# Two-part transformer stack with attention, expert routing and token mixing

A Trainium2 kernel in raw Bass, and a series of changes to it. Each change is traced through the code, then its result is given.

The kernel writes one program per engine inside a `Block` and orders the engines only with semaphores. The first part runs two layers of attention and routed experts on `x`, with weights streamed through the six-slot `ring`; the second part runs two more layers on the streams `y` and `x`. In each second-part layer the Vector engine normalises rows into `h2`, the Tensor engine transposes them through PSUM, the Scalar engine copies them to `hT2`, and the Tensor engine then projects section by section into `bank[n % 4]`, which the Scalar engine drains into `proj`. SP loads the section weights into three ring slots, the Pool queue loads the modulation rows, and much on-chip memory is reused between phases. Counts such as `h2T_mm`, `in_mm`, `proj`, `c_ss` and `y_mm` say when a bank or buffer may be read or refilled.

## The inputs

The reference program's inputs, by name, type and shape:

~~~text
x: float32 [1, 256, 1024]
c: float32 [1, 1024]
norm1_g: float32 [2, 1024]
norm2_g: float32 [2, 1024]
ada_w: float32 [2, 1024, 6144]
ada_b: float32 [2, 6144]
diff_w_in: float32 [1, 1024, 3072]
diff_w_out: float32 [1, 1024, 1024]
diff_lambda_q1: float32 [1, 64]
diff_lambda_k1: float32 [1, 64]
diff_lambda_q2: float32 [1, 64]
diff_lambda_k2: float32 [1, 64]
diff_subln_g: float32 [1, 128]
sb_w_in: float32 [1, 1024, 3072]
sb_w_out: float32 [1, 1024, 1024]
router_group_w: float32 [2, 1024, 4]
router_group_b: float32 [2, 4]
router_expert_w: float32 [2, 1024, 32]
router_expert_b: float32 [2, 4, 8]
expert_w_gate: float32 [2, 32, 1024, 512]
expert_w_up: float32 [2, 32, 1024, 512]
expert_w_down: float32 [2, 32, 512, 1024]
final_norm_g: float32 [1024]
c_2: float32 [1, 1024]
ctx_2: float32 [1, 256, 1024]
c_ctx_2: float32 [1024]
w_mod_2: float32 [2, 1024, 3072]
b_mod_2: float32 [2, 3072]
norm_g_2: float32 [2, 1024]
w_in_2: float32 [2, 1024, 2208]
w_fmix_2: float32 [2, 256, 256]
g_ln_g_2: float32 [2, 64]
g_ws_2: float32 [2, 4, 128, 128]
g_bs_2: float32 [2, 4, 128]
q_a_g_2: float32 [2, 256]
w_uq_2: float32 [2, 256, 768]
kv_a_g_2: float32 [2, 128]
w_ukv_2: float32 [2, 128, 1024]
q_norm_g_2: float32 [2, 96]
k_norm_g_2: float32 [2, 96]
w_out_2: float32 [2, 1024, 1024]
~~~

## The kernel

This version passes the check below. Parts that the changes do not touch are left out, as marked.

~~~python
from contextlib import ExitStack
import concourse.bass as bass
import numpy as np
from concourse import mybir
F32 = mybir.dt.float32
I32 = mybir.dt.int32
ALU = mybir.AluOpType
ACT = mybir.ActivationFunctionType
AX = mybir.AxisListType
P = 128
D = 1024
S = 256
TT = S // P
KT = D // P
HEADS_D = 8
HEADS_S = 16
HD = 64
NG, NE = 4, 8
NX = NG * NE
FH = 512
FK = FH // P
RING = 6
SLOT = KT * 512
UC = 6 * D // NX
NBIG = -1e30
A_HEADS, A_QK, A_NOPE, A_ROPE, A_V = 8, 96, 64, 32, 64
IN_W = 2208
WORK = 19200
EACH = dict(qkv_mm=12, qkv=12, proj_mm=4, oT=4, y_mm=4, hover_mm=1, hover=2, wsl_mm=1, wsl=1, cnt=1, gather_mm=NG + 1, hcur=2 * NG + 2,
# ... lines 30 to 36 left out
CONST_COLS = (("ident", P), ("suffix", P), ("minus", P), ("ones", P), ("before", P), ("iota", P), ("iota_over", P),
              ("dist0", P), ("dist1", S), ("strict", 3 * P), ("prio4", NG), ("prio8", NE))
CONST_W = sum(w for _, w in CONST_COLS)
# ... lines 40 to 45 left out
    def dist(q, k):
        return np.where(k // 64 <= q // 64, -np.abs(q - k), NBIG)
# ... lines 48 to 69 left out
    def __init__(self, eng, sem):
        self.eng, self.sem, self.n = eng, sem, 0
    def __call__(self, ins):
        self.n += 1
        ins.then_inc(self.sem, 1)
        self.eng.wait_ge(self.sem, self.n)
def build(nc, a, out):
    ctx = ExitStack()
    sb = lambda name, shape, dt=F32: ctx.enter_context(nc.sbuf_tensor(name, shape, dt))
    sems = {}
    def sem(name):
        if name not in sems:
            sems[name] = ctx.enter_context(nc.semaphore(name))
        return sems[name]
    with ctx:
        program(nc, a, out, sb, sem, ctx)
def program(nc, a, out, sb, sem, ctx):
# ... lines 87 to 93 left out
    psum = ctx.enter_context(nc.psum_tensor("psum", [P, 8, 512], F32))
    bank = [psum[:, i, :] for i in range(8)]
    mod = nc.dram_tensor("mod_scratch", (24, D), F32, kind="Internal").ap()
# ... lines 97 to 104 left out
        def __init__(self, start=0):
            self.at = start
        def __call__(self, *shape):
            n = int(np.prod(shape))
            v = work[:, self.at:self.at + n]
            self.at += n
            assert self.at <= WORK, self.at
            names = "abcd"[:len(shape)]
            if len(shape) == 1:
                return v
            return v.rearrange(f"p ({' '.join(names)}) -> p {' '.join(names)}", **dict(zip(names[1:], shape[1:])))
# ... lines 116 to 122 left out
    AB = 4
# ... lines 124 to 169 left out
        def __init__(self):
            self.at = 0
        def __call__(self, *shape):
            n = int(np.prod(shape))
            t = rt[:, self.at:self.at + n]
            self.at += n
            names = "abc"[:len(shape)]
            return t if len(shape) == 1 else t.rearrange(f"p ({' '.join(names)}) -> p {' '.join(names)}",
                                                         **dict(zip(names[1:], shape[1:])))
# ... lines 179 to 186 left out
    L_BASE = [0, 8 + 3 * NX]
    M_BASE = [8, 16 + 3 * NX]
    def slot(n):
        return n % RING
    def loaded(eng, n, g=None):
        eng.wait_ge(sem(f"loaded{slot(n)}"), 16 * (n // RING + 1) if g is None else (n // RING + 1) * 16 + g * 64)
    def free(n):
        return sem(f"used{slot(n)}")
    def wslot(n, rows_, cols):
        return ring[:, slot(n), :].rearrange("p (t n) -> p t n", t=rows_)[:, :, 0:cols] if cols else None
    block = ctx.enter_context(nc.Block())
    ST = 2 * TT
    SECTIONS = {"f": (0, 512), "gv": (512, 512), "gq": (1024, 512), "kv": (1536, 160), "a": (1696, 512)}
    ORDER = ("gq", "kv", "f", "gv", "a")
    tail = ring[:, 3:RING, :].rearrange("p r n -> p (r n)")
    t_at = [0]
    def cut2(*shape):
        n = int(np.prod(shape))
        t = tail[:, t_at[0]:t_at[0] + n]
        t_at[0] += n
        assert t_at[0] <= 3 * SLOT
        names = "abc"[:len(shape)]
        return t if len(shape) == 1 else t.rearrange(f"p ({' '.join(names)}) -> p {' '.join(names)}",
                                                     **dict(zip(names[1:], shape[1:])))
    y = cut2(TT, D)
    cst2 = cut2(CONST2_W)
# ... lines 213 to 231 left out
    FT = rows[:, 0, 0:512].rearrange("p (c s) -> p c s", c=2)
    wsT = rows[:, 1, 0:512].rearrange("p (h q) -> p h q", h=4)
    AT = rows[:, 2, :].rearrange("p (k c s) -> p k c s", k=2, c=2)
# ... lines 235 to 238 left out
    rope_c = C2["rope_cos"].rearrange("p (t e) -> p t e", t=TT)
    rope_s = C2["rope_sin"].rearrange("p (t e) -> p t e", t=TT)
    dft = [C2[n_].rearrange("p (t s) -> p t s", t=TT) for n_ in ("dft_cos", "dft_sin")]
    ss2, rs2 = small[:, 100:104], small[:, 104:108]
    ssc, rsc = small[:, 108:116], small[:, 116:124]
    ssh, rsh = ([small[:, at_ + 8 * k:at_ + 8 * k + 8] for k in range(2)] for at_ in (310, 326))
    bs = small[:, 140:144]
    bsr = small[0:4, 144:272]
    lm, lr = small[:, 272:288], small[:, 288:304]
    nm2, sm2, ri2 = small[:, 352:355], small[:, 356:360], small[:, 360:364]
    stream = lambda i: y[:, i, :] if i < TT else x[:, i - TT, :]
    def fills(l):
        return [(s_, i) for s_ in ORDER for i in range(ST) if l == 0 or i >= TT or s_ == "kv"]
    def fills_through(l, s_):
        return max(n for n, f in enumerate(fills(l)) if f[0] == s_) + 1
    def out_fills(l):
        return [(hf, i) for hf in range(2) for i in range(0 if l == 0 else TT, ST)]
    def weights2():
        r = []
        for l in range(2):
            r += [(l, s_, "in_mm", EACH["in_mm"] * l + fills_through(l, s_)) for s_ in ORDER]
            r += [(l, hf, "out_mm", EACH["out_mm"] * l + len(out_fills(l)) // 2 * (hf + 1)) for hf in range(2)]
        return r
    def units(l):
        return [(k, i) for i in range(ST) for k in range(2) if not (l and k and i < TT)]
    def attn(l):
        return [(s_, hd, qt) for s_ in range(l, 2) for hd in range(A_HEADS) for qt in range(TT)]
    def small_weights(eng, l, name):
        put = lambda dst, src, s_: eng.dma_start(dst, src).then_inc(sem(s_), 16)
        put(w_uq, a["w_uq_2"][l].rearrange("(c p) n -> p c n", p=P), name)
        put(w_ukv, a["w_ukv_2"][l], name)
        put(w_fm, a["w_fmix_2"][l].rearrange("(c p) n -> p c n", p=P), name)
        put(w_gs, a["g_ws_2"][l].rearrange("h p q -> p h q"), name)
        put(bsr, a["g_bs_2"][l], name)
        for t_, src in ((qa_g, "q_a_g_2"), (kva_g, "kv_a_g_2"), (qn_g, "q_norm_g_2"), (kn_g, "k_norm_g_2"),
                         (ln_g, "g_ln_g_2")):
            put(t_, a[src][l:l + 1, :].to_broadcast((P, a[src].shape[1])), name)
    def sp_second(sp):
        sp.wait_ge(sem("y_mm"), 8)
        sp.dma_start(y, a["ctx_2"][0].rearrange("(t p) d -> p t d", p=P)).then_inc(sem("y_in"), 16)
        for n, (l, what, _, _) in enumerate(weights2()):
            if n >= 3:
                _, _, s_, val = weights2()[n - 3]
                sp.wait_ge(sem(s_), val)
            if isinstance(what, str):
                c0, w = SECTIONS[what]
                src = a["w_in_2"][l][:, c0:c0 + w].rearrange("(p t) n -> p t n", t=KT)
            else:
                w = 512
                src = a["w_out_2"][l][:, what * 512:(what + 1) * 512].rearrange("(t p) n -> p t n", t=KT)
            sp.dma_start(ring[:, n % 3, 0:KT * w].rearrange("p (t n) -> p t n", t=KT), src).then_inc(sem(f"in2_{n % 3}"), 16)
            if n == 2:
                sp.dma_start(cst2, a["consts2"]).then_inc(sem("small_in"), 16)
                small_weights(sp, 0, "small_in")
        sp.wait_ge(sem("x_done"), 7)
        sp.dma_start(out[0].rearrange("(t p) d -> p t d", p=P), x[:]).then_inc(sem("out"), 16)
        sp.wait_ge(sem("out"), 16)
    def pool_second(pool):
        def get(dst, src, s_):
            pool.dma_start(dst, src).then_inc(sem(s_), 16)
        def row(k, l, r):
            n = 12 + k * 6 + l * 3 + r
            return mod[n:n + 1, :].to_broadcast((P, D))
        pool.wait_ge(sem("y_mm"), 8)
        for l in range(2):
            if l:
                pool.wait_ge(sem("f_out"), 2)
                pool.wait_ge(sem("g_out"), 1)
                small_weights(pool, 1, "pool_weights")
            get(rows[:, 0, :], row(0, l, 1), "rows2_in")
            get(rows[:, 1, :], row(0, l, 0), "rows2_in")
            get(rows[:, 2, :], a["norm_g_2"][l:l + 1, :].to_broadcast((P, D)), "rows2_in")
            if l:
                pool.wait_ge(sem("a_o"), 32)
            get(rows_y[:, 0, :], row(1, l, 1), "rows2_in")
            get(rows_y[:, 1, :], row(1, l, 0), "rows2_in")
            pool.wait_ge(sem("x_done"), 5 + l)
            get(rows[:, 3, :], row(0, l, 2), "gates2_in")
            get(rows[:, 4, :], row(1, l, 2), "gates2_in")
    def stream_rms(act, link, s_, l):
        if s_ == 0 and l == 0:
            act.wait_ge(sem("y_in"), 16)
        else:
            act.wait_ge(sem("x_done"), 5 + l)
        for i in range(TT * s_, TT * s_ + TT):
            link(nc.scalar.activation(h2[:, i, :], stream(i), ACT.Square, accum_out=ss2[:, i:i + 1]))
        part = slice(TT * s_, TT * s_ + TT)
        nc.scalar.activation(rs2[:, part], ss2[:, part], ACT.Sqrt, scale=1.0 / D, bias=small[:, 40:41]).then_inc(sem("rms"), 1)
    def stream_norm(dve, link, s_, l):
        V = nc.vector
        if s_ == 0:
            dve.wait_ge(sem("rows2_in"), 16 * 5 * (l + 1))
            link(V.scalar_tensor_tensor(rows_y[:, 0, :], rows_y[:, 0, :], 1.0, rows[:, 2, :], ALU.add, ALU.mult))
            link(V.scalar_tensor_tensor(rows[:, 0, :], rows[:, 0, :], 1.0, rows[:, 2, :], ALU.add, ALU.mult))
        dve.wait_ge(sem("rms"), 8 + s_ if l else 5 + 2 * s_)
        part = slice(TT * s_, TT * s_ + TT)
        link(V.reciprocal(rs2[:, part], rs2[:, part]))
        gain, shift = (rows[:, 0, :], rows[:, 1, :]) if s_ else (rows_y[:, 0, :], rows_y[:, 1, :])
        for i in range(TT * s_, TT * s_ + TT):
            link(V.scalar_tensor_tensor(h2[:, i, :], stream(i), rs2[:, i:i + 1], gain, ALU.mult, ALU.mult))
            V.tensor_tensor(h2[:, i, :], h2[:, i, :], shift, ALU.add).then_inc(sem("h2"), 1)
    def act_second(act, link, copy):
        def sqrt(dst, src, n, done):
            nc.scalar.activation(dst, src, ACT.Sqrt, scale=1.0 / n, bias=small[:, 40:41]).then_inc(sem(done), 1)
        for l in range(2):
            if l:
                stream_rms(act, link, 0, 1)
            stream_rms(act, link, 1, l)
            for t in range(KT):
                act.wait_ge(sem("h2T_mm"), EACH["h2T_mm"] * l + t + 1)
                copy(hT2[:, t, :], bank[t]).then_inc(sem("h2T"), 1)
            for n, (s_, i) in enumerate(fills(l)):
                act.wait_ge(sem("in_mm"), EACH["in_mm"] * l + n + 1)
                c0, w = SECTIONS[s_]
                src = bank[n % 4]
                half = w // 2
                if s_ == "a":
                    ins = nc.scalar.activation(proj[:, i, c0:c0 + w], src, ACT.Silu)
                elif s_ in ("f", "gq"):
                    lo = s_ == "gq"
                    link(nc.scalar.activation(proj[:, i, c0:c0 + half], src[:, 0:half], ACT.Silu if lo else ACT.Copy))
                    ins = nc.scalar.activation(proj[:, i, c0 + half:c0 + w], src[:, half:w], ACT.Copy if lo else ACT.Silu)
                else:
                    ins = copy(proj[:, i, c0:c0 + w], src[:, 0:w])
                ins.then_inc(sem("proj"), 1)
            act.wait_ge(sem("c_ss"), EACH["c_ss"] * l + 1)
            link(nc.scalar.activation(rsc[:, 0:4], ssc[:, 0:4], ACT.Sqrt, scale=1.0 / 256, bias=small[:, 40:41]))
            sqrt(rsc[:, 4:8], ssc[:, 4:8], P, "c_rms")
            act.wait_ge(sem("v_ss"), EACH["v_ss"] * l + 1)
            sqrt(lr, lr, HD, "v_rms")
            act.wait_ge(sem("c_mm"), EACH["c_mm"] * l + 1)
            for c in range(2):
                link(copy(cqT[:, c, :], bank[c]))
            copy(ckvT, bank[2]).then_inc(sem("cT"), 1)
            U = units(l)
            def take_unit(n):
                k, i = U[n]
                b = 2 * (n % 2)
                t_ = tok[n % 3]
                act.wait_ge(sem("u_mm"), EACH["u_mm"] * l + n + 1)
                if k:
                    ins = copy(t_.rearrange("p (b h) e -> p b (h e)", b=2), psum[:, b:b + 2, 0:384])
# ... lines 381 to 386 left out
            def unit_rms(n):
                act.wait_ge(sem("u_ss"), EACH["u_ss"] * l + n + 1)
                sqrt(rsh[n % 2], ssh[n % 2], A_QK, "u_rms")
# ... lines 390 to 412 left out
            A = attn(l)
            for k in range(len(A) + 2):
                if k < len(A):
                    nk = (2 + 2 * A[k][0]) * P
                    act.wait_ge(sem("a_max"), EACH["a_max"] * l + k + 1)
                    if k >= 4:
                        act.wait_ge(sem("a_o"), EACH["a_o"] * l + k - 3)
                    nc.scalar.activation(pe_[:, k % 3, 0:nk], bank[k % 3][:, 0:nk], ACT.Exp, bias=nm2[:, k % 3:k % 3 + 1],
                                         accum_out=sm2[:, k % 4:k % 4 + 1]).then_inc(sem("a_exp"), 1)
# ... lines 422 to 426 left out
                        sem("a_pT"), 1)
            for c in range(8):
                act.wait_ge(sem("mixT_mm"), EACH["mixT_mm"] * l + c + 1)
                lo = 0 if l == 0 else S
                copy(mixT[:, c, lo:2 * S], bank[c][:, lo:2 * S]).then_inc(sem("mixT"), 1)
    def dve_second(dve, link):
        V = nc.vector
        for l in range(2):
            if l:
                stream_norm(dve, link, 0, 1)
            stream_norm(dve, link, 1, l)
            dve.wait_ge(sem("h2"), EACH["h2"] * l + ST)
            dve.wait_ge(*((sem("pool_weights"), 128 + 160) if l else (sem("small_in"), 176)))
            dve.wait_ge(sem("proj"), EACH["proj"] * l + len(fills(l)))
            q0 = 0 if l == 0 else TT
            nq = ST - q0
            cq, ckv = proj[:, q0:, 1280:1536], proj[:, :, 1536:1664]
            sq = qT2.rearrange("p a b -> p (a b)")
            sq_q = sq[:, 0:nq * 256].rearrange("p (t n) -> p t n", t=nq)
            sq_k = sq[:, 1024:1536].rearrange("p (t n) -> p t n", t=ST)
            if l:
                link(V.memset(ssc[:, 0:TT], 0.0))
            link(V.tensor_tensor(sq_q, cq, cq, ALU.mult))
            link(V.tensor_reduce(ssc[:, q0:ST], sq_q, AX.X, ALU.add))
            link(V.tensor_tensor(sq_k, ckv, ckv, ALU.mult))
            V.tensor_reduce(ssc[:, 4:8], sq_k, AX.X, ALU.add).then_inc(sem("c_ss"), 1)
            gv = [proj[:, i, 768:1024].rearrange("p (h e) -> p h e", h=4) for i in range(q0, ST)]
            sq_v = [sq[:, 2048 + 256 * i:2304 + 256 * i].rearrange("p (h e) -> p h e", h=4) for i in range(nq)]
            if l:
                link(V.memset(lr, 1.0))
            for i, g_ in enumerate(gv):
                m_, r_ = lm[:, 4 * i:4 * i + 4], lr[:, 4 * i:4 * i + 4]
                link(V.tensor_reduce(m_, g_, AX.X, ALU.add))
                link(V.tensor_scalar(m_, m_, 1.0 / HD, None, ALU.mult))
                link(V.tensor_tensor(g_, g_, m_.unsqueeze(2).to_broadcast((P, 4, HD)), ALU.subtract))
                link(V.tensor_tensor(sq_v[i], g_, g_, ALU.mult))
                ins = V.tensor_reduce(r_, sq_v[i], AX.X, ALU.add)
                if i < nq - 1:
                    link(ins)
            ins.then_inc(sem("v_ss"), 1)
            dve.wait_ge(sem("c_rms"), EACH["c_rms"] * l + 1)
            link(V.reciprocal(rsc, rsc))
            for i in range(ST):
                if i >= q0:
                    link(V.scalar_tensor_tensor(proj[:, i, 1280:1536], proj[:, i, 1280:1536], rsc[:, i:i + 1], qa_g, ALU.mult, ALU.mult))
                V.scalar_tensor_tensor(proj[:, i, 1536:1664], proj[:, i, 1536:1664], rsc[:, 4 + i:5 + i], kva_g,
                                       ALU.mult, ALU.mult).then_inc(sem("c_n"), 1)
            dve.wait_ge(sem("v_rms"), EACH["v_rms"] * l + 1)
            link(V.reciprocal(lr, lr))
            for i, g_ in enumerate(gv):
                link(V.tensor_tensor(g_, g_, lr[:, 4 * i:4 * i + 4].unsqueeze(2).to_broadcast((P, 4, HD)), ALU.mult))
                V.tensor_tensor(g_, g_, ln_g.unsqueeze(1).to_broadcast((P, 4, HD)), ALU.mult).then_inc(sem("v_n"), 1)
            link(V.tensor_scalar(qn_g, qn_g, A_QK ** -0.5, None, ALU.mult))
            U = units(l)
            def unit_squares(n):
                dve.wait_ge(sem("tok"), EACH["tok"] * l + n + 1)
                link(V.tensor_tensor(sqr, tok[n % 3], tok[n % 3], ALU.mult))
                V.tensor_reduce(ssh[n % 2], sqr, AX.X, ALU.add).then_inc(sem("u_ss"), 1)
                dve.wait_ge(sem("u_ss"), EACH["u_ss"] * l + n + 1)
# ... lines 486 to 514 left out
            for s_ in range(l, 2):
                dve.wait_ge(sem("fm_mm"), EACH["fm_mm"] * l + s_ - l + 1)
                V.tensor_tensor(proj[:, 2 * s_:2 * s_ + 2, 0:256], bank[3].rearrange("p (t n) -> p t n", t=2),
                                proj[:, 2 * s_:2 * s_ + 2, 256:512], ALU.mult).then_inc(sem("f_out"), 1)
            dve.wait_ge(sem("sg_mm"), EACH["sg_mm"] * l + 1)
            for hd in range(4):
                u_ = proj[:, q0:, 512 + hd * HD:512 + (hd + 1) * HD]
                src = bank[6 + hd // 2][:, (hd % 2) * 256:(hd % 2) * 256 + nq * HD].rearrange("p (t e) -> p t e", t=nq)
                link(V.scalar_tensor_tensor(u_, src, bs[:, hd:hd + 1], u_, ALU.add, ALU.mult))
            V.tensor_tensor(proj[:, q0:, 512:768], proj[:, q0:, 512:768], proj[:, q0:, 1024:1280], ALU.mult).then_inc(
                sem("g_out"), 1)
            A = attn(l)
            for k in range(len(A) + 3):
                if k < len(A):
                    nk = (2 + 2 * A[k][0]) * P
                    dve.wait_ge(sem("a_s"), EACH["a_s"] * l + k + 1)
                    if k >= 3:
                        dve.wait_ge(sem("a_exp"), EACH["a_exp"] * l + k - 2)
                    V.tensor_reduce(nm2[:, k % 3:k % 3 + 1], bank[k % 3][:, 0:nk], AX.X, ALU.max, negate=True).then_inc(
                        sem("a_max"), 1)
                if k >= 3:
# ... lines 536 to 540 left out
                    V.scalar_tensor_tensor(g_, bank[5 + u % 2][:, 0:A_V], ri2[:, u % 4:u % 4 + 1], g_, ALU.mult, ALU.mult).then_inc(
                        sem("a_o"), 1)
                    dve.wait_ge(sem("a_o"), EACH["a_o"] * l + u + 1)
            tmp = qT2.rearrange("p a b -> p (a b)")[:, 2 * D:]
            F = out_fills(l)
            dve.wait_ge(sem("gates2_in"), 32 * (l + 1))
            for n, (hf, i) in enumerate(F):
# ... lines 548 to 551 left out
                    dve.wait_ge(sem("out_used"), EACH["out_used"] * l + n - 3)
                link(V.tensor_tensor(tmp[:, n % 4 * 512:n % 4 * 512 + 512], bank[n % 4], gate, ALU.mult))
                ins = V.tensor_tensor(dst, dst, tmp[:, n % 4 * 512:n % 4 * 512 + 512], ALU.add)
                if n < len(F) - 1:
                    ins.then_inc(sem("out_used"), 1)
            ins.then_inc(sem("x_done"), 1)
            dve.wait_ge(sem("x_done"), 6 + l)
    def pe_second(pe, mm):
        T = nc.tensor
        for l in range(2):
            q0 = 0 if l == 0 else TT
            nq = ST - q0
            pe.wait_ge(sem("h2"), EACH["h2"] * l + ST)
            for t in range(KT):
                for i in range(ST):
                    ins = T.transpose(bank[t][:, i * P:(i + 1) * P], h2[:, i, t:D:KT], ident)
                ins.then_inc(sem("h2T_mm"), 1)
            W = weights2()
            pe.wait_ge(sem("h2T"), EACH["h2T"] * l + KT)
            for n, (s_, i) in enumerate(fills(l)):
                r = next(j for j, w in enumerate(W) if w[:2] == (l, s_))
                pe.wait_ge(sem(f"in2_{r % 3}"), 16 * (r // 3 + 1))
                if n >= 4:
                    pe.wait_ge(sem("proj"), EACH["proj"] * l + n - 3)
                w = SECTIONS[s_][1]
                wt = ring[:, r % 3, 0:KT * w].rearrange("p (t n) -> p t n", t=KT)
                for t in range(KT):
                    ins = mm(bank[n % 4][:, 0:w], hT2[:, t, i * P:(i + 1) * P], wt[:, t, :], t == 0, t == KT - 1)
                ins.then_inc(sem("in_mm"), 1)
            pe.wait_ge(*((sem("pool_weights"), 128 + 160) if l else (sem("small_in"), 176)))
            for hd in range(4):
                T.transpose(bank[6][:, hd * P:(hd + 1) * P], w_gs[:, hd, :], ident)
            T.transpose(bank[7][:, 0:4], bsr, ident[0:4, 0:4]).then_inc(sem("ws_mm"), 1)
            pe.wait_ge(sem("c_n"), EACH["c_n"] * l + ST)
            for i in range(ST):
                if i >= q0:
                    for c in range(2):
                        T.transpose(bank[c][:, i * P:(i + 1) * P], proj[:, i, 1280 + c * P:1408 + c * P], ident)
                ins = T.transpose(bank[2][:, i * P:(i + 1) * P], proj[:, i, 1536:1664], ident)
            ins.then_inc(sem("c_mm"), 1)
            pe.wait_ge(sem("cT"), EACH["cT"] * l + 1)
            U = units(l)
            def unit(n):
                k, i = U[n]
                b = 2 * (n % 2)
                if n >= 2:
# ... lines 598 to 641 left out
            ins.then_inc(sem("sg_mm"), 1)
            pe.wait_ge(sem("uT"), EACH["uT"] * l + len(U))
            pe.wait_ge(sem("fa"), EACH["fa"] * l + 2 - l)
            A = attn(l)
            for k in range(len(A) + 3):
# ... lines 647 to 661 left out
                if k >= 3:
# ... lines 663 to 665 left out
                    if u >= 2:
                        pe.wait_ge(sem("a_o"), EACH["a_o"] * l + u - 1)
                    n = 2 + 2 * s_
                    for j in range(n):
                        ins = mm(bank[5 + u % 2][:, 0:A_V], pT[:, u % 3, j, :], v2[:, j, hd, :], j == 0, j == n - 1)
                    ins.then_inc(sem("a_pv"), 1)
            pe.wait_ge(sem("a_o"), EACH["a_o"] * l + len(A))
            pe.wait_ge(sem("g_out"), EACH["g_out"] * l + 1)
            pe.wait_ge(sem("f_out"), EACH["f_out"] * l + 2 - l)
# ... lines 675 to 690 left out
    def _(sp):
        def room(n, g=None):
            if g is None:
                if n >= RING:
                    sp.wait_ge(free(n), n // RING)
            else:
                sp.wait_ge(free(n), n // RING + 4 * g)
        def ada_unit(l, u, g, w_ap, b_ap):
            sp.wait_ge(sem("ada_row"), NX * (l + 1) + g * NE + u - 1)
            sp.dma_start(ada_w[:, u % 2, :].rearrange("p (t n) -> p t n", t=KT), w_ap).then_inc(sem(f"ada_in{u % 2}"), 16)
            sp.dma_start(ada_bias[0:1, u % 2, :], b_ap).then_inc(sem(f"ada_in{u % 2}"), 16)
        ada = a["ada_w"]
        def ada_src(l, u, g):
            w = ada[l].rearrange("(p t) (g n) -> p t g n", t=KT, g=NG)
            b = a["ada_b"][l:l + 1, :].rearrange("a (g n) -> a g n", g=NG)
            c = u * UC
            if isinstance(g, int):
                return w[:, :, g, c:c + UC], b[:, g, c:c + UC]
            return (w[:, :, bass.ds(g, 1), c:c + UC].rearrange("p t g n -> p t (g n)"),
                    b[:, bass.ds(g, 1), c:c + UC].rearrange("a g n -> a (g n)"))
        def ada2_src(u, g):
            l, c = u // 4, (u % 4) * UC
            w = a["w_mod_2"][l].rearrange("(p t) (g n) -> p t g n", t=KT, g=NG)
            b = a["b_mod_2"][l:l + 1, :].rearrange("a (g n) -> a g n", g=NG)
            return (w[:, :, bass.ds(g, 1), c:c + UC].rearrange("p t g n -> p t (g n)"),
                    b[:, bass.ds(g, 1), c:c + UC].rearrange("a g n -> a (g n)"))
        def weight(l, n):
            room(L_BASE[l] + n)
            W = a[loads[l][n]][0]
            if n < 6:
                src = W[:, n * 512:(n + 1) * 512].rearrange("(p t) n -> p t n", t=KT)
            else:
                src = W[:, (n - 6) * 512:(n - 5) * 512].rearrange("(t p) n -> p t n", t=KT)
            sp.dma_start(wslot(L_BASE[l] + n, KT, 512), src).then_inc(sem(f"loaded{slot(L_BASE[l] + n)}"), 16)
        sp.dma_start(cst[:], a["consts"]).then_inc(sem("consts"), 16)
        for k, name in enumerate(("c", "c_2", "c_ctx_2")):
            src = a[name] if len(a[name].shape) == 2 else a[name].rearrange("(a n) -> a n", a=1)
            sp.dma_start(cond[:, k, :], src.rearrange("a (p t) -> p (a t)", p=P)).then_inc(sem("cond_in"), 16)
        sp.dma_start(x[:], a["x"][0].rearrange("(t p) d -> p t d", p=P)).then_inc(sem("x_in"), 16)
        sp.dma_start(bias0, a["ada_b"][0:1, :]).then_inc(sem("cond_in"), 16)
        for n in range(NX):
            if n >= AB:
                sp.wait_ge(sem("ada_mm"), n - AB + 1)
            sp.dma_start(ada0[:, n % AB], ada_src(0, n % NE, n // NE)[0]).then_inc(sem(f"start_in{n % AB}"), 16)
            if n >= NX - 4:
                weight(0, n - NX + 4)
        sp.wait_ge(sem("ada_mm"), NX)
        for l in range(2):
            for n in range(0 if l else 4, 8):
                weight(l, n)
            with sp.Fori(0, NG) as g:
                for e in range(NE):
                    ada_unit(l, e, g, *(ada_src(1, e, g) if l == 0 else ada2_src(e, g)))
                    for j, name in enumerate(("expert_w_gate", "expert_w_up", "expert_w_down")):
                        n = M_BASE[l] + 3 * e + j
                        room(n, g)
                        W = a[name][l].rearrange("(g e) k n -> g e k n", g=NG)[bass.ds(g, 1), e]
                        sp.dma_start(ring[:, slot(n), :], W.rearrange("g (p t) n -> p (g t n)", p=P)).then_inc(
                            sem(f"loaded{slot(n)}"), 16)
        sp_second(sp)
    @block.gpsimd
    def _(pool):
        def row_load(i, src):
            pool.dma_start(rows[:, i, :], src).then_inc(sem("rows_in"), 16)
        def store_unit(u, g, n, off, conds):
            pool.wait_ge(sem("ada_row"), n)
            for k in range(conds):
                dst = off(k)
                pool.dma_start(dst, ada_row[0:1, u % 2, k * UC:(k + 1) * UC]).then_inc(sem(f"ada_out{u % 2}"), 16)
        def first_dst(l, u, g):
            v_ = modf[:, l * 6 * D:(l + 1) * 6 * D].rearrange("o (g n) -> o g n", g=NG)
            if isinstance(g, int):
                return lambda k: v_[:, g, u * UC:(u + 1) * UC]
            return lambda k: v_[:, bass.ds(g, 1), u * UC:(u + 1) * UC].rearrange("o g n -> o (g n)")
        def second_dst(u, g):
            def off(k):
                lo = 12 * D + (k * 2 + u // 4) * 3 * D
                v_ = modf[:, lo:lo + 3 * D].rearrange("o (g n) -> o g n", g=NG)
                return v_[:, bass.ds(g, 1), (u % 4) * UC:(u % 4 + 1) * UC].rearrange("o g n -> o (g n)")
            return off
        def stage_rows(n):
            l, half = n // 2, n % 2
            for par in range(2):
                if n or par == 0:
                    pool.wait_ge(sem(f"ada_out{par}"), 16 * (1 + 16 * l))
            if n:
                pool.wait_ge(sem("h_done"), n)
            if n >= 2:
                pool.wait_ge(sem("x_done"), n - 1)
            r = 6 * l + 3 * half
            row_load(0, mod[r + 1:r + 2, :].to_broadcast((P, D)))
# ... lines 782 to 784 left out
        for half in range(2):
            pool.wait_ge(sem("ada_row"), NX // 2 * (half + 1))
            w = 3 * D
            pool.dma_start(modf[:, half * w:(half + 1) * w], bias0[:, half * w:(half + 1) * w]).then_inc(sem(f"ada_out{half}"), 16)
            if half == 0:
                stage_rows(0)
        for k, name in enumerate(("diff_lambda_q1", "diff_lambda_k1", "diff_lambda_q2", "diff_lambda_k2")):
            pool.dma_start(lqk[:, k, :], a[name][0:1, :].to_broadcast((P, HD))).then_inc(sem("lam_in"), 16)
        pool.dma_start(sub_g, a["diff_subln_g"][0:1, :].to_broadcast((P, P))).then_inc(sem("lam_in"), 16)
        for l in range(2):
            if l:
                stage_rows(2)
            stage_rows(2 * l + 1)
            pool.wait_ge(sem("x_done"), 2 * l + 1)
            pool.dma_start(r_w[:, :, 0:NG], a["router_group_w"][l].rearrange("(p t) n -> p t n", t=KT)).then_inc(sem("pool_weights"), 16)
            pool.dma_start(r_w[:, :, NG:], a["router_expert_w"][l].rearrange("(p t) n -> p t n", t=KT)).then_inc(sem("pool_weights"), 16)
            pool.dma_start(r_b[:, 0:NG], a["router_group_b"][l:l + 1, :].to_broadcast((P, NG))).then_inc(sem("pool_weights"), 16)
            pool.dma_start(r_b[:, NG:NG + NX], a["router_expert_b"][l:l + 1].rearrange("a g e -> a (g e)")
                           .to_broadcast((P, NX))).then_inc(sem("pool_weights"), 16)
            with pool.Fori(0, NG) as g:
                for u in range(NE):
                    store_unit(u, g, NX * (l + 1) + g * NE + u + 1, first_dst(1, u, g) if l == 0 else second_dst(u, g),
                               1 if l == 0 else 2)
        pool.wait_ge(sem("h_done"), 4)
        row_load(3, a["final_norm_g"].rearrange("(a n) -> a n", a=1).to_broadcast((P, D)))
        for par in range(2):
            pool.wait_ge(sem(f"ada_out{par}"), 16 * (1 + 16 + 32))
        pool_second(pool)
    def stick_act(act, link, copy):
        act.preload_act_table_set("natural_log_exp_and_others")
        for k in range(HEADS_S + 2):
            if k < HEADS_S:
# ... lines 817 to 821 left out
                link(nc.scalar.activation(t, t, ACT.Exp, scale=-1.0))
                nc.scalar.activation(e_, t, ACT.Ln, bias=1.0).then_inc(sem("s_ln"), 1)
            if 1 <= k <= HEADS_S:
                j = k - 1
# ... lines 826 to 832 left out
    def _(act):
        link = Chain(act, sem("act_step"))
        copy = lambda o_, i_: nc.scalar.activation(o_, i_, ACT.Copy)
        def square_norm(n):
            for t in range(TT):
                if n:
                    act.wait_ge(sem("x_done" if t else "x_half"), n)
                else:
                    act.wait_ge(sem("x_in"), 16)
                link(nc.scalar.activation(h[:, t, :], x[:, t, :], ACT.Square, accum_out=ss[:, t:t + 1]))
            act.wait_ge(sem("eps"), 1)
            nc.scalar.activation(ss, ss, ACT.Sqrt, scale=1.0 / D, bias=small[:, 40:41]).then_inc(sem("rms"), 1)
        def take_hT(n):
            for j in range(4):
                act.wait_ge(sem("hT_mm"), 4 * n + j + 1)
                copy(hT[:, 2 * j:2 * j + 2, :], bank[j][:].rearrange("p (t s) -> p t s", t=2)).then_inc(sem("hT_done"), 1)
# ... lines 849 to 862 left out
        def diff_exp(u):
            nk = P if u % 2 == 0 else S
            act.wait_ge(sem("d_scores"), u + 1)
            for m in range(2):
                c = 2 * (u % 3) + m
                nc.scalar.activation(sc_[u % 3][:, m, 0:nk], sc_[u % 3][:, m, 0:nk], ACT.Exp,
                                     bias=small[:, 48 + c:49 + c], accum_out=small[:, 56 + c:57 + c]).then_inc(sem("d_exp"), 1)
        def diff_awT(u):
            n = 1 + u % 2
            act.wait_ge(sem("d_tr"), u + 1)
            copy(awT[u % 3][:, 0:n, :], bank[6][:, 0:n * P].rearrange("p (k q) -> p k q", k=n)).then_inc(sem("d_awT"), 1)
        def take_oT(l):
            for j in range(4):
                act.wait_ge(sem("oT_mm"), j + 1)
                copy(oT[:, 2 * j:2 * j + 2, :], bank[j][:].rearrange("p (t s) -> p t s", t=2)).then_inc(sem("oT"), 1)
# ... lines 878 to 880 left out
            def take_rows(n):
                act.wait_ge(sem("gather_mm"), EACH["gather_mm"] * l + n)
                for k in range(2):
                    copy(hcur[:, 4 * k:4 * k + 4, :], bank[k].rearrange("p (t s) -> p t s", t=4)).then_inc(sem("hcur"), 1)
# ... lines 885 to 895 left out
                def silu(e):
                    act.wait_ge(sem("gu"), EACH["gu"] * l + g * NE + e + 1)
                    nc.scalar.activation(s_act, bank[2 * (e % 2)][:], ACT.Silu).then_inc(sem("silu"), 1)
                def take_hid(e):
                    act.wait_ge(sem("hid_tr"), EACH["hid_tr"] * l + g * NE + e + 1)
                    copy(hidT, bank[4][:].rearrange("p (t s) -> p t s", t=FK)).then_inc(sem("hidT"), 1)
# ... lines 902 to 929 left out
        for l in range(2):
# ... lines 931 to 933 left out
            if l == 0:
# ... lines 935 to 942 left out
                nc.scalar.activation(small[:, 80:96], small[:, 64:80], ACT.Sqrt, scale=1.0 / P,
                                     bias=small[:, 41:42]).then_inc(sem("sub_rms"), 1)
                take_oT(l)
            else:
# ... lines 947 to 958 left out
    def _(dve):
        link = Chain(dve, sem("dve_step"))
        V = nc.vector
# ... lines 962 to 972 left out
        def ada_take(l, g, u, nconds):
            dve.wait_ge(sem("ada_mm"), NX * (l + 1) + g * NE + u + 1)
            dve.wait_ge(sem(f"ada_out{u % 2}"), 16 * (1 + 16 * l + (g * 4 + u // 2) * nconds))
            for k in range(nconds):
                ins = V.tensor_tensor(ada_row[0:1, u % 2, k * UC:(k + 1) * UC], bank[7][0:1, k * UC:(k + 1) * UC],
                                      ada_bias[0:1, u % 2, :], ALU.add)
            ins.then_inc(sem("ada_row"), 1)
        def norm_rows(n):
            dve.wait_ge(sem("rows_in"), 64 * (n + 1))
            link(V.scalar_tensor_tensor(rows[:, 0, :], rows[:, 0, :], 1.0, rows[:, 3, :], ALU.add, ALU.mult))
            dve.wait_ge(sem("rms"), n + 1)
            link(V.reciprocal(rstd, ss))
            for t in range(TT):
                link(V.scalar_tensor_tensor(h[:, t, :], x[:, t, :], rstd[:, t:t + 1], rows[:, 0, :], ALU.mult, ALU.mult))
            link(V.tensor_tensor(h[:, 0, :], h[:, 0, :], rows[:, 1, :], ALU.add))
            V.tensor_tensor(h[:, 1, :], h[:, 1, :], rows[:, 1, :], ALU.add).then_inc(sem("h_done"), 1)
            dve.wait_ge(sem("h_done"), n + 1)
        def update_x(n, name, scr):
            gate = rows[:, 2 if n % 2 == 0 else 4, :]
            for i in range(4):
                t, hf = i // 2, i % 2
                dve.wait_ge(sem(name), EACH[name] * (n // 2) + i + 1)
                link(V.tensor_tensor(scr[:, t, hf * 512:hf * 512 + 512], bank[i][:], gate[:, hf * 512:hf * 512 + 512], ALU.mult))
                if hf:
                    V.tensor_tensor(x[:, t, :], x[:, t, :], scr[:, t, :], ALU.add).then_inc(sem("x_done" if t else "x_half"), 1)
            dve.wait_ge(sem("x_done"), n + 1)
        def diff_scores(u):
            hd, qt = u // 2, u % 2
# ... lines 1001 to 1021 left out
        def diff_out(u):
            dve.wait_ge(sem("d_pv"), u + 1)
            V.tensor_copy(o[:, u % 2, (u // 2) * P:(u // 2 + 1) * P], bank[4 + u % 2][:, 0:P]).then_inc(sem("d_o"), 1)
        def router(l):
            bc = lambda t, n_: t.unsqueeze(2).to_broadcast((P, TT, n_))
            dve.wait_ge(sem("pool_weights"), 64 * (l + 1))
            dve.wait_ge(sem("logits"), EACH["logits"] * l + 1)
            logits = bank[0][:, 0:TT * (NG + NX)].rearrange("p (t n) -> p t n", t=TT)
# ... lines 1030 to 1032 left out
            def first_max(hot, t_, mx, tmp, prio, n_):
                link(V.tensor_reduce(mx, t_, AX.X, ALU.max))
                link(V.tensor_tensor(tmp, t_, bc(mx, n_), ALU.is_ge))
                link(V.tensor_tensor(tmp, tmp, prio.unsqueeze(1).to_broadcast((P, TT, n_)), ALU.mult))
                link(V.tensor_reduce(pm, tmp, AX.X, ALU.max))
                link(V.tensor_tensor(hot, tmp, bc(pm, n_), ALU.is_equal))
# ... lines 1039 to 1096 left out
        link(V.memset(small[:, 40:41], 1e-6))
        V.memset(small[:, 41:42], 1e-5).then_inc(sem("eps"), 1)
        dve.wait_ge(sem("consts"), 16)
        dve.wait_ge(sem("cond"), 1)
# ... lines 1101 to 1106 left out
        for l in range(2):
            if l:
                norm_rows(2)
            if l == 0:
# ... lines 1111 to 1126 left out
                link(V.tensor_tensor(sq, o4, o4, ALU.mult))
                V.tensor_reduce(small[:, 64:80], sq, AX.X, ALU.add).then_inc(sem("sub_ss"), 1)
                dve.wait_ge(sem("sub_rms"), 1)
                link(V.reciprocal(small[:, 80:96], small[:, 80:96]))
# ... lines 1131 to 1160 left out
        link(V.scalar_tensor_tensor(x[:, 0, :], x[:, 0, :], rstd[:, 0:1], rows[:, 3, :], ALU.mult, ALU.mult))
        V.scalar_tensor_tensor(x[:, 1, :], x[:, 1, :], rstd[:, 1:2], rows[:, 3, :], ALU.mult, ALU.mult).then_inc(sem("x_done"), 1)
        dve.wait_ge(sem("x_done"), 5)
        dve_second(dve, link)
    @block.tensor
    def _(pe):
        T = nc.tensor
        def mm(out_, lhsT, rhs, start, stop):
            return T.matmul(out_, lhsT, rhs, start=start, stop=stop, skip_group_check=True)
        def transpose_h(n):
            pe.wait_ge(sem("h_done"), n + 1)
            for j in range(4):
                for i in range(4):
                    t, tile = 2 * j + i // 2, i % 2
                    ins = T.transpose(bank[j][:, i * P:(i + 1) * P], h[:, tile, t:D:KT], ident)
                ins.then_inc(sem("hT_mm"), 1)
# ... lines 1177 to 1259 left out
        def stick_attention():
            pe.wait_ge(sem("qkv"), 24)
            for k in range(HEADS_S + 2):
                if k < HEADS_S:
# ... lines 1264 to 1267 left out
                    mm(b[:, 0:S], kT[lo:lo + HD, c, 0:P], qT[lo:lo + HD, c, :], True, True)
                    mm(b[:, S:384], kT[lo:lo + HD, c, P:S], qT[lo:lo + HD, c, P:S], False, True).then_inc(sem("s_z"), 1)
                if 1 <= k <= HEADS_S:
                    j = k - 1
# ... lines 1272 to 1312 left out
        def gather(pick, b0, b1):
            for t in range(KT):
                for tile in range(TT):
                    ins = mm(bank[(b0, b1)[t // 4]][:, (t % 4) * P:(t % 4 + 1) * P], h[:, tile, t:D:KT], pick[:, tile],
                             tile == 0, tile == 1)
            return ins
# ... lines 1319 to 1325 left out
                def gate_up(e, j, t0, t1, who, b):
                    w = wslot(mb + 3 * e + j, KT, 512)
                    for t in range(t0, t1):
                        ins = mm(bank[b + j][:], who[:, t, :], w[:, t, :], t == 0, t == KT - 1)
                    return ins
                def turn(src, b_sem):
                    for t in range(FK):
                        ins = T.transpose(bank[4][:, t * P:(t + 1) * P], src[:, t:FH:FK], ident)
                    ins.then_inc(b_sem, 1)
                def down(e, b0, first, last_):
                    w = ring[:, slot(mb + 3 * e + 2), :].rearrange("p (t n) -> p t n", t=FK)
                    for t in range(FK):
                        for k in range(2):
                            ins = mm(bank[b0 + k][:], hidT[:, t, :], w[:, t, k * 512:(k + 1) * 512], first and t == 0, last_ and t == FK - 1)
                    return ins
# ... lines 1341 to 1410 left out
NAMES = (
# ... lines 1412 to 1417 left out
def kernel(**inputs):
# ... lines 1419 to 1423 left out
    a = {n: nc.dram_tensor("in_" + n, v.shape, mybir.dt.from_np(v.dtype), kind="ExternalInput").ap() for n, v in arrays.items()}
    out = nc.dram_tensor("out_x", (1, S, D), F32, kind="ExternalOutput").ap()
# ... lines 1426 to 1429 left out
~~~

## The check

Each version is built for the chip and then run in the instruction-level simulator with its race detector on. The run must end, and the outputs must be finite and agree with the reference within bounds. A version can fail by a data race (a PSUM bank conflict among them), a semaphore race, a deadlock, NaN or inf, wrong values, a read of memory that it has not written, or a refusal by the build. The simulator fills memory that was never written with NaN and refuses most reads of bytes that still belong to an earlier tile.

## Change 1, to the kernel above

~~~diff
--- before.py
+++ after.py
@@ -436,8 +436,7 @@
                 stream_norm(dve, link, 0, 1)
             stream_norm(dve, link, 1, l)
             dve.wait_ge(sem("h2"), EACH["h2"] * l + ST)
-            dve.wait_ge(*((sem("pool_weights"), 128 + 160) if l else (sem("small_in"), 176)))
-            dve.wait_ge(sem("proj"), EACH["proj"] * l + len(fills(l)))
+            dve.wait_ge(sem("proj"), EACH["proj"] * l + max(fills_through(l, "gq"), fills_through(l, "kv")))
             q0 = 0 if l == 0 else TT
             nq = ST - q0
             cq, ckv = proj[:, q0:, 1280:1536], proj[:, :, 1536:1664]
@@ -450,6 +449,7 @@
             link(V.tensor_reduce(ssc[:, q0:ST], sq_q, AX.X, ALU.add))
             link(V.tensor_tensor(sq_k, ckv, ckv, ALU.mult))
             V.tensor_reduce(ssc[:, 4:8], sq_k, AX.X, ALU.add).then_inc(sem("c_ss"), 1)
+            dve.wait_ge(sem("proj"), EACH["proj"] * l + fills_through(l, "gv"))
             gv = [proj[:, i, 768:1024].rearrange("p (h e) -> p h e", h=4) for i in range(q0, ST)]
             sq_v = [sq[:, 2048 + 256 * i:2304 + 256 * i].rearrange("p (h e) -> p h e", h=4) for i in range(nq)]
             if l:
~~~

The change lets the Vector engine start its squares once sections "gq" and "kv" are in `proj`, adds a wait for "gv", and drops its wait on `small_in` or `pool_weights`. Two things are to be checked: whether each `proj` count covers the sections read after it, and whether `qa_g`, `kva_g`, `ln_g` and `qn_g` have landed before the Vector engine reads them.

`proj` rises once per fill, on the fill's last Scalar instruction, and that queue is strict FIFO. With sections in the order gq, kv, f, gv, a, the first wait is the 8th fill of layer 0 and the 6th of layer 1, the end of "kv". The squares read columns 1280:1536 and 1536:1664, inside "gq" and "kv". The second wait is the 16th and 10th fill, the end of "gv", ahead of `proj[:, i, 768:1024]`. Each count covers its reads.

The gains are read behind `c_rms`, raised after the last fill. In layer 0 SP issues `small_weights` before weight load 3, and "gv" fills wait for that load's `in2_0` at 32. It spans 128 partitions, so all 16 DMA engines signal. The Trainium skill's DMA page says each increment lands after every earlier write of its engine, so the gains have landed.

In layer 1 the Pool queue issues the gains before the row loads. `stream_norm` waits for `rows2_in` at 160, all ten loads, each signalled by 16 engines. The same rule orders these reads.

Verdict: it passes the check.

Result: the version passed the check.

## Change 2, on top of change 1

~~~diff
--- before.py
+++ after.py
@@ -197,7 +197,7 @@
     block = ctx.enter_context(nc.Block())
     ST = 2 * TT
     SECTIONS = {"f": (0, 512), "gv": (512, 512), "gq": (1024, 512), "kv": (1536, 160), "a": (1696, 512)}
-    ORDER = ("gq", "kv", "f", "gv", "a")
+    ORDER = (("gq", "kv", "gv", "f", "a"), ("kv", "gq", "gv", "f", "a"))
     tail = ring[:, 3:RING, :].rearrange("p r n -> p (r n)")
     t_at = [0]
     def cut2(*shape):
@@ -248,7 +248,7 @@
     nm2, sm2, ri2 = small[:, 352:355], small[:, 356:360], small[:, 360:364]
     stream = lambda i: y[:, i, :] if i < TT else x[:, i - TT, :]
     def fills(l):
-        return [(s_, i) for s_ in ORDER for i in range(ST) if l == 0 or i >= TT or s_ == "kv"]
+        return [(s_, i) for s_ in ORDER[l] for i in range(ST) if l == 0 or i >= TT or s_ == "kv"]
     def fills_through(l, s_):
         return max(n for n, f in enumerate(fills(l)) if f[0] == s_) + 1
     def out_fills(l):
@@ -256,7 +256,7 @@
     def weights2():
         r = []
         for l in range(2):
-            r += [(l, s_, "in_mm", EACH["in_mm"] * l + fills_through(l, s_)) for s_ in ORDER]
+            r += [(l, s_, "in_mm", EACH["in_mm"] * l + fills_through(l, s_)) for s_ in ORDER[l]]
             r += [(l, hf, "out_mm", EACH["out_mm"] * l + len(out_fills(l)) // 2 * (hf + 1)) for hf in range(2)]
         return r
     def units(l):
@@ -277,6 +277,8 @@
         sp.wait_ge(sem("y_mm"), 8)
         sp.dma_start(y, a["ctx_2"][0].rearrange("(t p) d -> p t d", p=P)).then_inc(sem("y_in"), 16)
         for n, (l, what, _, _) in enumerate(weights2()):
+            if n == 0:
+                sp.wait_ge(sem("rows2_in"), 16 * 5)
             if n >= 3:
                 _, _, s_, val = weights2()[n - 3]
                 sp.wait_ge(sem(s_), val)
@@ -299,7 +301,6 @@
         def row(k, l, r):
             n = 12 + k * 6 + l * 3 + r
             return mod[n:n + 1, :].to_broadcast((P, D))
-        pool.wait_ge(sem("y_mm"), 8)
         for l in range(2):
             if l:
                 pool.wait_ge(sem("f_out"), 2)
@@ -308,8 +309,7 @@
             get(rows[:, 0, :], row(0, l, 1), "rows2_in")
             get(rows[:, 1, :], row(0, l, 0), "rows2_in")
             get(rows[:, 2, :], a["norm_g_2"][l:l + 1, :].to_broadcast((P, D)), "rows2_in")
-            if l:
-                pool.wait_ge(sem("a_o"), 32)
+            pool.wait_ge(*((sem("a_o"), 32) if l else (sem("y_mm"), 8)))
             get(rows_y[:, 0, :], row(1, l, 1), "rows2_in")
             get(rows_y[:, 1, :], row(1, l, 0), "rows2_in")
             pool.wait_ge(sem("x_done"), 5 + l)
@@ -343,10 +343,15 @@
         for l in range(2):
             if l:
                 stream_rms(act, link, 0, 1)
-            stream_rms(act, link, 1, l)
-            for t in range(KT):
-                act.wait_ge(sem("h2T_mm"), EACH["h2T_mm"] * l + t + 1)
-                copy(hT2[:, t, :], bank[t]).then_inc(sem("h2T"), 1)
+            for k in range(2):
+                if k == 0 and l:
+                    stream_rms(act, link, 1, l)
+                if k and l == 0:
+                    stream_rms(act, link, 1, l)
+                for t in range(0, KT, 2):
+                    act.wait_ge(sem("h2T_mm"), EACH["h2T_mm"] * l + k * KT // 2 + t // 2 + 1)
+                    copy(hT2[:, t:t + 2, k * S:(k + 1) * S], bank[4 + t // 2].rearrange("p (t n) -> p t n", t=2)).then_inc(
+                        sem("h2T"), 1)
             for n, (s_, i) in enumerate(fills(l)):
                 act.wait_ge(sem("in_mm"), EACH["in_mm"] * l + n + 1)
                 c0, w = SECTIONS[s_]
@@ -361,11 +366,12 @@
                 else:
                     ins = copy(proj[:, i, c0:c0 + w], src[:, 0:w])
                 ins.then_inc(sem("proj"), 1)
-            act.wait_ge(sem("c_ss"), EACH["c_ss"] * l + 1)
-            link(nc.scalar.activation(rsc[:, 0:4], ssc[:, 0:4], ACT.Sqrt, scale=1.0 / 256, bias=small[:, 40:41]))
-            sqrt(rsc[:, 4:8], ssc[:, 4:8], P, "c_rms")
-            act.wait_ge(sem("v_ss"), EACH["v_ss"] * l + 1)
-            sqrt(lr, lr, HD, "v_rms")
+                if n + 1 == fills_through(l, "f"):
+                    act.wait_ge(sem("c_ss"), EACH["c_ss"] * l + 1)
+                    link(nc.scalar.activation(rsc[:, 0:4], ssc[:, 0:4], ACT.Sqrt, scale=1.0 / 256, bias=small[:, 40:41]))
+                    sqrt(rsc[:, 4:8], ssc[:, 4:8], P, "c_rms")
+                    act.wait_ge(sem("v_ss"), EACH["v_ss"] * l + 1)
+                    sqrt(lr, lr, HD, "v_rms")
             act.wait_ge(sem("c_mm"), EACH["c_mm"] * l + 1)
             for c in range(2):
                 link(copy(cqT[:, c, :], bank[c]))
@@ -464,6 +470,7 @@
                 if i < nq - 1:
                     link(ins)
             ins.then_inc(sem("v_ss"), 1)
+            dve.wait_ge(*((sem("pool_weights"), 128 + 160) if l else (sem("small_in"), 176)))
             dve.wait_ge(sem("c_rms"), EACH["c_rms"] * l + 1)
             link(V.reciprocal(rsc, rsc))
             for i in range(ST):
@@ -561,14 +568,23 @@
         for l in range(2):
             q0 = 0 if l == 0 else TT
             nq = ST - q0
-            pe.wait_ge(sem("h2"), EACH["h2"] * l + ST)
-            for t in range(KT):
-                for i in range(ST):
-                    ins = T.transpose(bank[t][:, i * P:(i + 1) * P], h2[:, i, t:D:KT], ident)
-                ins.then_inc(sem("h2T_mm"), 1)
+            def turn_stream(k):
+                for t in range(KT):
+                    for i in range(TT):
+                        ins = T.transpose(bank[4 + t // 2][:, (t % 2 * TT + i) * P:(t % 2 * TT + i + 1) * P],
+                                          h2[:, TT * k + i, t:D:KT], ident)
+                    if t % 2:
+                        ins.then_inc(sem("h2T_mm"), 1)
+            pe.wait_ge(sem("x_done"), 4 + 2 * l)
+            pe.wait_ge(sem("h2"), EACH["h2"] * l + TT)
+            turn_stream(0)
             W = weights2()
-            pe.wait_ge(sem("h2T"), EACH["h2T"] * l + KT)
+            pe.wait_ge(sem("h2T"), EACH["h2T"] * l + KT // 2)
             for n, (s_, i) in enumerate(fills(l)):
+                if n == TT:
+                    pe.wait_ge(sem("h2"), EACH["h2"] * l + ST)
+                    turn_stream(1)
+                    pe.wait_ge(sem("h2T"), EACH["h2T"] * l + KT)
                 r = next(j for j, w in enumerate(W) if w[:2] == (l, s_))
                 pe.wait_ge(sem(f"in2_{r % 3}"), 16 * (r // 3 + 1))
                 if n >= 4:
@@ -582,6 +598,7 @@
             for hd in range(4):
                 T.transpose(bank[6][:, hd * P:(hd + 1) * P], w_gs[:, hd, :], ident)
             T.transpose(bank[7][:, 0:4], bsr, ident[0:4, 0:4]).then_inc(sem("ws_mm"), 1)
+            pe.wait_ge(sem("proj"), EACH["proj"] * l + len(fills(l)))
             pe.wait_ge(sem("c_n"), EACH["c_n"] * l + ST)
             for i in range(ST):
                 if i >= q0:
~~~

The change orders the sections per layer, transposes and copies `h2` by stream through banks 4 to 7, moves the square roots after section "f", and re-places several waits. Two things are to be checked: whether each fill reads only columns of `hT2` already copied for its stream, and whether `c_ss` and `v_ss` can be raised while the Scalar engine still has fills to drain.

In `turn_stream(k)`, steps `t` and `t + 1` (even `t`) fill 256 columns each of `bank[4 + t // 2]`, and `h2T_mm` rises four times per stream. The copies move the same halves to `hT2[:, t:t + 2, k * S:(k + 1) * S]`. Fills 0 and 1 are "gq" in layer 0 and "kv" in layer 1, both with `i` 0 and 1, columns 0:256, behind four `h2T`. Those four also free banks 4 to 7 for `turn_stream(1)`, and fill 2 waits for eight. Every fill reads copied columns.

The Scalar engine stops for `c_ss` after "f", with 16 `proj` increments made in layer 0 and 10 in layer 1. The Vector engine needs 8 or 6 for `c_ss` and 12 or 8 for `v_ss`; its wait on `small_in` or `pool_weights` comes after both. Both rise, and the fills of "a" resume.

The Tensor engine's added wait for all 20 or 12 fills keeps its transposes after `c_n` off undrained banks. `rows_y` keeps its `y_mm` wait, now directly before its loads. The loads into `rows[:, 0:3, :]` now precede that wait, behind `x_done` 3 and `h_done` 4, after those rows' last readers in the first part.

Verdict: it passes the check.

Result: the version passed the check.

## Change 3, on top of change 2

~~~diff
--- before.py
+++ after.py
@@ -343,15 +343,10 @@
         for l in range(2):
             if l:
                 stream_rms(act, link, 0, 1)
-            for k in range(2):
-                if k == 0 and l:
-                    stream_rms(act, link, 1, l)
-                if k and l == 0:
-                    stream_rms(act, link, 1, l)
-                for t in range(0, KT, 2):
-                    act.wait_ge(sem("h2T_mm"), EACH["h2T_mm"] * l + k * KT // 2 + t // 2 + 1)
-                    copy(hT2[:, t:t + 2, k * S:(k + 1) * S], bank[4 + t // 2].rearrange("p (t n) -> p t n", t=2)).then_inc(
-                        sem("h2T"), 1)
+            stream_rms(act, link, 1, l)
+            for t in range(KT):
+                act.wait_ge(sem("h2T_mm"), EACH["h2T_mm"] * l + t + 1)
+                copy(hT2[:, t, :], bank[t]).then_inc(sem("h2T"), 1)
             for n, (s_, i) in enumerate(fills(l)):
                 act.wait_ge(sem("in_mm"), EACH["in_mm"] * l + n + 1)
                 c0, w = SECTIONS[s_]
@@ -366,12 +361,11 @@
                 else:
                     ins = copy(proj[:, i, c0:c0 + w], src[:, 0:w])
                 ins.then_inc(sem("proj"), 1)
-                if n + 1 == fills_through(l, "f"):
-                    act.wait_ge(sem("c_ss"), EACH["c_ss"] * l + 1)
-                    link(nc.scalar.activation(rsc[:, 0:4], ssc[:, 0:4], ACT.Sqrt, scale=1.0 / 256, bias=small[:, 40:41]))
-                    sqrt(rsc[:, 4:8], ssc[:, 4:8], P, "c_rms")
-                    act.wait_ge(sem("v_ss"), EACH["v_ss"] * l + 1)
-                    sqrt(lr, lr, HD, "v_rms")
+            act.wait_ge(sem("c_ss"), EACH["c_ss"] * l + 1)
+            link(nc.scalar.activation(rsc[:, 0:4], ssc[:, 0:4], ACT.Sqrt, scale=1.0 / 256, bias=small[:, 40:41]))
+            sqrt(rsc[:, 4:8], ssc[:, 4:8], P, "c_rms")
+            act.wait_ge(sem("v_ss"), EACH["v_ss"] * l + 1)
+            sqrt(lr, lr, HD, "v_rms")
             act.wait_ge(sem("c_mm"), EACH["c_mm"] * l + 1)
             for c in range(2):
                 link(copy(cqT[:, c, :], bank[c]))
~~~

The change returns the Scalar engine to copying `hT2` one whole bank per `t` after `stream_rms`, and to taking the square roots after all fills. Two things are to be checked: whether the wait for `c_ss` and `v_ss` after the last fill leaves every engine able to proceed, and whether `bank[t]` holds all of `hT2[:, t, :]` when `h2T_mm` admits its copy.

The Scalar engine now waits for `c_ss` after all fills, having raised `proj` 20 times in layer 0 and 12 times in layer 1. The Vector engine needs 8 or 6 of these for `c_ss` and 12 or 8 for `v_ss`. The Tensor engine's wait for `len(fills(l))` is met as well, and `c_n` follows `c_rms`. Every engine can proceed.

In the version it starts from, `turn_stream(0)` puts steps `t` and `t + 1` (even `t`) of stream 0 into `bank[4 + t // 2]` and raises `h2T_mm` four times. Counts 1 to 4 now admit `copy(hT2[:, t, :], bank[t])` for `t` 0 to 3, and banks 0 to 3 hold no transposed row of `h2`. Four `h2T` let fills 0 and 1 run on these columns.

`turn_stream(1)` then overwrites banks 4 to 7 with stream 1, and copies 4 to 7 follow. Bank 4 holds steps 0 and 1 of stream 1, yet it goes to `hT2[:, 4, :]`, which should hold step 4 of both streams. No access is unordered, but the projections multiply wrong operands and the output is wrong.

Verdict: it gives wrong values.

Result: the version gave wrong values.

~~~text
output 0 (1, 256, 1024): relative error 1.974e+02 (under 2e-2 is asked for); farthest at (0, 62, 84): 296336.46875 for 86.32839965820312
~~~

## Change 4, to the kernel above

~~~diff
--- before.py
+++ after.py
@@ -361,11 +361,12 @@
                 else:
                     ins = copy(proj[:, i, c0:c0 + w], src[:, 0:w])
                 ins.then_inc(sem("proj"), 1)
-            act.wait_ge(sem("c_ss"), EACH["c_ss"] * l + 1)
-            link(nc.scalar.activation(rsc[:, 0:4], ssc[:, 0:4], ACT.Sqrt, scale=1.0 / 256, bias=small[:, 40:41]))
-            sqrt(rsc[:, 4:8], ssc[:, 4:8], P, "c_rms")
-            act.wait_ge(sem("v_ss"), EACH["v_ss"] * l + 1)
-            sqrt(lr, lr, HD, "v_rms")
+                if n + 1 == fills_through(l, "f"):
+                    act.wait_ge(sem("c_ss"), EACH["c_ss"] * l + 1)
+                    link(nc.scalar.activation(rsc[:, 0:4], ssc[:, 0:4], ACT.Sqrt, scale=1.0 / 256, bias=small[:, 40:41]))
+                    sqrt(rsc[:, 4:8], ssc[:, 4:8], P, "c_rms")
+                    act.wait_ge(sem("v_ss"), EACH["v_ss"] * l + 1)
+                    sqrt(lr, lr, HD, "v_rms")
             act.wait_ge(sem("c_mm"), EACH["c_mm"] * l + 1)
             for c in range(2):
                 link(copy(cqT[:, c, :], bank[c]))
~~~

The change moves the Scalar engine's waits on `c_ss` and `v_ss`, with their square roots, into the fill loop after the last fill of section "f". Two things are to be checked: whether the Vector engine can raise `c_ss` and `v_ss` with only the fills through "f" drained, and whether the Tensor engine's transposes after `c_n` find banks 0 to 2 drained.

`ORDER` is gq, kv, f, gv, a, so in layer 0 `fills_through(l, "f")` is 12. After its twelfth fill the Scalar engine has raised `proj` to 12 and waits for `c_ss` at 1. The Vector engine raises `c_ss` on a reduction behind `dve.wait_ge(sem("proj"), EACH["proj"] * l + len(fills(l)))`, which asks for 20 in layer 0. The eight missing increments belong to "gv" and "a", and their drains stand behind the Scalar engine's wait.

The Tensor engine cannot break this. From fill 4 on it waits for `proj` at `n - 3`, so it runs through fill 15 and stops at fill 16, which needs 13. The Scalar engine waits for the Vector engine, the Vector engine waits for the Scalar engine, and neither count can move.

The transposes after `c_n` lie beyond this point and are never reached. Banks 0 to 2 would be drained for them, because the Vector engine raises `c_n` only after its own wait for all 20 `proj` increments. The kernel deadlocks in layer 0.

Verdict: it deadlocks.

Result: the version deadlocked.

~~~text
DeadlockException: Deadlock detected!
simulate(): machine quiescent with 61 timeline(s) still parked — deadlock:
  core 0 I-1711: parked on SemWait { wait: SyncWait { sync_type: semaphore, id: 198, ant_name: Some("c_ss"), wait_mode: sem_ge_imm, wait_value: Some(1), wait_reg: None }, receive_overhead_ns: 8 }
  core 0 I-1713: parked on DeviceAcquire { device: Engine { engine: Activation, component: WAIT_STAGE }, role: OTHER, parts: DeviceParts { mask: 65535, mode: 0 } }
  core 0 I-1715: parked on DeviceAcquire { device: Engine { engine: Activation, component: WAIT_STAGE }, role: OTHER, parts: DeviceParts { mask: 65535, mode: 0 } }
  core 0 I-1717: parked on DeviceAcquire { device: Engine { engine: Activation, component: WAIT_STAGE }, role: OTHER, parts: DeviceParts { mask: 65535, mode: 0 } }
[cut]
~~~
